# A change to a kernel

A Trainium2 kernel in raw Bass. Each change is traced through the code before it is run; then its result is given, and at the end why.

## The inputs

From the reference program:

~~~python
D_MODEL = 2048
BATCH = 1
SEQ = 256
DEPTH = 1
CHUNK = 64
Q_BLOCK = 128
HEAD_DIM = 128
SB_HEADS = 8
DN_HEADS = 8
SB_WIDTH = SB_HEADS * HEAD_DIM
DN_WIDTH = DN_HEADS * HEAD_DIM
MIX_WIDTH = SB_WIDTH + DN_WIDTH
SHORT_CONV = 4
FFN_CONV = 3
D_FF = 5632
IN_COLS = 3 * SB_WIDTH + 4 * DN_WIDTH + 2 * DN_HEADS
EPS = 1e-6
kernel_name = "sb_gdn_hybrid_convffn_block"
_drawn_inputs = setup_inputs
def setup_inputs(seed: int = 0) -> dict:
    key = jax.random.key(seed)
    ks = jax.random.split(key, 20)
    f32 = jnp.float32
    nrm = lambda k, shape, s: jax.random.normal(k, shape, f32) * s
    gain = lambda k, shape: 1.0 + 0.05 * jax.random.normal(k, shape, f32)
    dt = jnp.exp(jax.random.uniform(ks[5], (DEPTH, DN_HEADS), f32, math.log(1e-3), math.log(1e-1)))
    return {
        "x": jax.random.normal(ks[0], (BATCH, SEQ, D_MODEL), f32),
        "w_in": nrm(ks[1], (DEPTH, D_MODEL, IN_COLS), D_MODEL ** -0.5),
        "sb_out_gain": gain(ks[2], (DEPTH, HEAD_DIM)),
        "dn_conv_w": nrm(ks[3], (DEPTH, SHORT_CONV, 3 * DN_WIDTH), SHORT_CONV ** -0.5),
        "dn_a_log": jnp.log(jax.random.uniform(ks[4], (DEPTH, DN_HEADS), f32, 1.0, 16.0)),
        "dn_dt_bias": dt + jnp.log(-jnp.expm1(-dt)),
        "dn_out_gain": gain(ks[6], (DEPTH, HEAD_DIM)),
        "w_out": nrm(ks[7], (DEPTH, MIX_WIDTH, D_MODEL), MIX_WIDTH ** -0.5),
        "ln_mix_pre": gain(ks[8], (DEPTH, D_MODEL)),
        "ln_mix_post": gain(ks[9], (DEPTH, D_MODEL)),
        "w_up": nrm(ks[10], (DEPTH, D_MODEL, 2 * D_FF), D_MODEL ** -0.5),
        "ffn_conv_w": nrm(ks[11], (DEPTH, FFN_CONV, 2 * D_FF), FFN_CONV ** -0.5),
        "ffn_conv_b": nrm(ks[12], (DEPTH, 2 * D_FF), 0.01),
        "w_down": nrm(ks[13], (DEPTH, D_FF, D_MODEL), D_FF ** -0.5),
        "ln_ffn_pre": gain(ks[14], (DEPTH, D_MODEL)),
        "ln_ffn_post": gain(ks[15], (DEPTH, D_MODEL)),
    }
def setup_inputs(seed=0):
    import zlib
    import numpy as np
    out = dict(_drawn_inputs(seed))
    spreads = {}
    factors = {'dn_out_gain': 2.669, 'ffn_conv_b': 7.09}
    for name, (base, spread) in spreads.items():
        noise = np.random.default_rng([zlib.crc32(name.encode()), seed]).standard_normal(out[name].shape)
        drawn = base * np.exp(spread * noise) if base else spread * noise
        out[name] = __import__('jax').numpy.asarray(drawn.astype(out[name].dtype))
    for name, factor in factors.items():
        out[name] = (out[name] * factor).astype(out[name].dtype)
    return out
~~~

## The kernel

This version passes the check below. Parts that the changes do not touch are left out, as marked.

~~~python
from contextlib import ExitStack
import numpy as np
import concourse.bass as bass
from concourse import mybir
P = 128
T = 256
D = 2048
KT = D // P
DFF = 5632
FT = DFF // P
HEADS = 8
NJ = T // P
# ... lines 13 to 16 left out
CHUNK = 2048
RAW = 4
PIECE = CHUNK // 4
RING = 8
AHEAD = 6
BATCHES = 2
BH = HEADS // BATCHES
FEAT_GROUPS = 10
IN_GROUPS = 14
OUT_GROUPS = 4
SKIPPED = 4 * (IN_GROUPS - FEAT_GROUPS + OUT_GROUPS)
UP_STEPS = FT // GROUP
IN_CHUNKS = IN_GROUPS * 4
OUT_CHUNKS = OUT_GROUPS * 4
UP_CHUNKS = UP_STEPS * 8
NB = D // 512
DOWN_CHUNKS = NB * FT // 4
CHUNKS = IN_CHUNKS + OUT_CHUNKS + UP_CHUNKS + DOWN_CHUNKS
BASE = 16
LEVELS = 3
NBLK = P // BASE
UNITS = BH * NJ
# ... lines 39 to 55 stand in the diff
        PLACE["mask", _b, _g] = _l + 6 + _g
        PLACE["pack", _b, _g] = _l + 9 + _g
        PLACE["qt", _b, _g] = _l + 12 + _g
# ... lines 59 to 66 stand in the diff
    for _i in range(BASE):
        PLACE["row", _b, _i] = _l + 21 + _i
    for _i in range(2 * LEVELS):
        PLACE["x", 2 * LEVELS * _b + _i] = _l + 41 + 9 * _i // 4
# ... lines 71 to 91 stand in the diff
    f32r = mybir.dt.float32r
    ALU = mybir.AluOpType
    ACT = mybir.ActivationFunctionType
    ctx = ExitStack()
    with ctx:
        def sb(name, shape, dt=f32):
# ... lines 98 to 100 left out
        xfeat = sb("xfeat", [P, KT, T])
        res = xfeat[:, :, :].rearrange("p k t -> p (k t)").rearrange("p (j d) -> p j d", j=NJ)
        raw = sb("raw", [P, RAW, CHUNK])
# ... lines 104 to 106 left out
        ident = sb("ident", [P, P])
        ones = sb("ones", [P, P])
        gains = sb("gains", [P, 2, KT])
        ssq = sb("ssq", [P, 2, NJ, NB])
        stat = sb("stat", [P, 4, NJ])
# ... lines 112 to 114 left out
        gate = sb("gate", [P, 3, HEADS])
        mark = sb("mark", [P, 4])
# ... lines 117 to 119 left out
        xhl = nc.alloc_sbuf_tensor_at("xhl", [P, KT, 2, T], f32r, offset=base)
# ... lines 121 to 123 left out
        base += KT * 2 * T * 4
# ... lines 125 to 127 left out
        mix = nc.alloc_sbuf_tensor_at("mix_hl", [P, KT, 2, T], f32r, offset=base)
# ... lines 129 to 136 left out
        tmat = cut(UNITS * P).rearrange("p (u n) -> p u n", n=P)
        tmatT = cut(UNITS * P).rearrange("p (u n) -> p u n", n=P)
        ltri = cut(UNITS * P).rearrange("p (u n) -> p u n", n=P)
        qa = cut(UNITS * P).rearrange("p (u n) -> p u n", n=P)
        dm = cut(HEADS * T).rearrange("p (h t) -> p h t", t=T)
        lmask = cut(LEVELS * P).rearrange("p (l n) -> p l n", n=P)
        pos_block = cut(P)
        packed = cut(UNITS * BASE).rearrange("p (u i) -> p u i", i=BASE)
        terms = cut(UNITS * BASE).rearrange("p (u i) -> p u i", i=BASE)
        base_cols = cut(UNITS * BASE).rearrange("p (u i) -> p u i", i=BASE)
        block_row = cut(BASE)
        triu = cut(P)
        kd = cut(BH * P).rearrange("p (i n) -> p i n", n=P)
        b0 = used[0]
        xb = cut(2 * 4 * P).rearrange("p (b u n) -> p b u n", b=2, n=P)
        bb = cut(2 * 4 * P).rearrange("p (b u n) -> p b u n", b=2, n=P)
        block_l = arena[:, b0:b0 + BASE * UNITS * BASE].rearrange("p (j u i) -> p j u i", j=BASE, i=BASE)
# ... lines 154 to 159 stand in the diff
        conv = proj[:, 52:56, :]
        vtok = arena[:, 48 * T:56 * T].rearrange("p (j d) -> p j d", j=NJ)
        ztok = dm.rearrange("p h t -> p (h t)").rearrange("p (j d) -> p j d", j=NJ)
        xsq = arena[:, a0:a0 + D]
        xdiag = arena[:, a0 + D:a0 + D + T].rearrange("p (j c) -> p j c", j=NJ)
        wba = arena[:, 48 * T:48 * T + KT * 16].rearrange("p (k n) -> p k n", n=16)
        wba_hl = nc.alloc_sbuf_tensor_at("wba_hl", [P, KT, 2, 16], f32r, offset=base + 4 * 49 * T)
# ... lines 167 to 181 left out
        ps = [ctx.enter_context(nc.psum_tensor(f"bank{i}", [P, 512], f32)) for i in range(8)]
        raw_full = [sem(f"raw_full{i}") for i in range(RAW)]
        hi_ready = sem("hi_ready")
        lo_ready = sem("lo_ready")
# ... lines 186 to 190 left out
        def s(name):
            if name not in T_:
                T_[name] = sem(name)
            return T_[name]
        scratch = [nc.dram_tensor(f"base_rows{b}", (P, UNITS * BASE), f32, kind="Internal").ap() for b in range(BATCHES)]
        gate_rows = nc.dram_tensor("gate_rows", (ALL_UNITS, P), f32, kind="Internal").ap()
# ... lines 197 to 199 left out
        SO_TOK = [spb[:, i, 768:1024] for i in range(4)]
        ZB = [ps[4], ps[5], ps[6], ps[7]]
# ... lines 202 to 205 left out
        def half_columns(v, lv, side):
            w = BASE << lv
# ... lines 208 to 210 left out
        def block_n(b):
            return slice(8 * b, 8 * b + 8)
        block = ctx.enter_context(nc.Block())
        NX = 4
        @block.sync
        def _(sp):
# ... lines 217 to 223 stand in the diff
                                 ).then_inc(raw_full[slot], 16)
            for j in range(NJ):
                for b in range(2):
                    sp.wait_ge(s("y_ready"), 2 * j + b + 1)
                    sp.dma_start(out[:, j, b * 1024:(b + 1) * 1024], res[:, j, b * 1024:(b + 1) * 1024]
                                 ).then_inc(out_done, 16)
            sp.wait_ge(out_done, 64)
        @block.gpsimd
        def _(pool):
            n = [0]
            def step(ins):
                n[0] += 1
                ins.then_inc(s("pool_step"), 1)
                pool.wait_ge(s("pool_step"), n[0])
            pool.memset(ones[:, :], 1.0).then_inc(s("const_ready"), 1)
            step(pool.memset(ident[:, :], 0.0))
            pool.affine_select(out=ident[:, :], in_=ident[:, :], compare_op=ALU.not_equal, fill=1.0, base=0,
                               pattern=[[-1, P]], channel_multiplier=1).then_inc(s("const_ready"), 1)
            step(pool.memset(triu[:, :], 1.0))
            pool.affine_select(out=triu[:, :], in_=triu[:, :], compare_op=ALU.is_ge, fill=0.0, base=0,
                               pattern=[[1, P]], channel_multiplier=-1).then_inc(s("const_ready"), 1)
            step(pool.memset(pos_block[:, :], 1.0))
            m = pos_block.rearrange("p (b i) -> p b i", i=BASE)
            step(pool.affine_select(out=m, in_=m, compare_op=ALU.is_ge, fill=0.0, base=0,
                                    pattern=[[-BASE, NBLK], [0, BASE]], channel_multiplier=1))
            step(pool.affine_select(out=m, in_=m, compare_op=ALU.is_ge, fill=0.0, base=BASE - 1,
                                    pattern=[[BASE, NBLK], [0, BASE]], channel_multiplier=-1))
            for lv in range(LEVELS):
                w = BASE << lv
                na = P // (2 * w)
                m = lmask[:, lv, :].rearrange("p (a b r) -> p a b r", b=2, r=w)
                step(pool.memset(lmask[:, lv, :], 1.0))
                step(pool.affine_select(out=m, in_=m, compare_op=ALU.is_ge, fill=0.0, base=-1,
                                        pattern=[[0, na], [1, 2], [0, w]], channel_multiplier=0))
                step(pool.affine_select(out=m, in_=m, compare_op=ALU.is_ge, fill=0.0, base=0,
# ... lines 259 to 261 left out
            at = [-1]
            def follow(place):
                while at[0] < place:
                    at[0] += 1
                    g, j = divmod(at[0] - 13, 16)
                    if j < GROUP and 0 <= g < FEAT_GROUPS:
                        n_ = 4 * g + j
                        pool.wait_ge(bank_free, n_ + 5)
                        if n_ == 0:
                            pool.wait_ge(s("x_scale"), 1)
                        tile = proj[:, GROUP_TILE[g] + j, :]
                        query = 1 if 32 <= GROUP_TILE[g] < 40 else 0
                        pool.tensor_tensor(tile, tile, token_scale[:, query, :], ALU.mult).then_inc(s("scaled"), 1)
            def each(v):
                return v.rearrange("p (a c) -> p a c", a=1).to_broadcast([P, 4, P])
            def level_b(i):
# ... lines 278 to 280 left out
                if r < 2:
                    pool.wait_ge(s("base_row"), BASE * (b + 1))
# ... lines 283 to 300 left out
            def z_gain(b):
                for j in range(NJ):
                    pool.wait_ge(s("tok_evac"), 4 + 2 * b + j + 1)
                    v = ztok[:, j, 512 * b:512 * b + 512].rearrange("p (a c) -> p a c", c=P)
                    pool.tensor_tensor(v, v, each(hgains[:, 1, :]), ALU.mult).then_inc(s("z_gain"), 1)
            for b in range(BATCHES):
# ... lines 307 to 309 left out
                pool.affine_select(out=d, in_=d, compare_op=ALU.is_ge, fill=0.0, base=0,
                                   pattern=[[0, UNITS], [1, P]], channel_multiplier=-1).then_inc(s("dmask"), 1)
# ... lines 312 to 319 left out
                for g in range(2):
                    follow(PLACE["spread", b, g])
                    pool.wait_ge(s("base_row"), BASE * (b + 1))
                    pool.tensor_tensor(
# ... lines 324 to 326 left out
                        ALU.mult).then_inc(s("spread"), 1)
# ... lines 328 to 330 left out
            pool.wait_ge(s("b_ready"), 2 * LEVELS * BATCHES)
# ... lines 332 to 345 left out
            pool.wait_ge(s("zturn_mm"), 2 * BATCHES)
            pool.wait_ge(s("ot_mm"), HEADS)
# ... lines 348 to 350 left out
            def up_scale(g):
                for q in range(GROUP):
                    pool.wait_ge(bank_free, g * 4 + (q + 5 - SKIPPED))
                    tile = fhist[:, q, 2:2 + T]
                    pool.tensor_tensor(tile, tile, token_scale[:, 0, :], ALU.mult).then_inc(s("up_scaled"), 1)
# ... lines 356 to 370 left out
        def _(act_e):
            def split(g, i):
                slot, quarter = (i // 4) % RAW, i % 4
                if quarter == 0:
                    act_e.wait_ge(raw_full[slot], (g + i // 16) * 16 + 16)
# ... lines 376 to 378 left out
            def halves(n, j, b, used):
                act_e.wait_ge(piece_used, used)
                act_e.wait_ge(bank_free, n + 1)
                nc.scalar.activation(halfs[j % 4], ps[b][:, T:2 * T], ACT.Copy).then_inc(half_ready, 1)
# ... lines 383 to 393 left out
            act_e.dma_start(gate[:, 0:2, :], dn_gate).then_inc(s("gate_in"), 16)
            act_e.dma_start(hgains[:, :, :], head_gains).then_inc(s("small_in"), 16)
            def token_evac(g):
                n_ = g - FEAT_GROUPS
                for j in range(NJ):
# ... lines 399 to 402 left out
                    dst, func = (vtok, ACT.Copy) if n_ < 2 else (ztok, ACT.Silu)
                    nc.scalar.activation(dst[:, j, 512 * (n_ % 2):512 * (n_ % 2) + 512], ps[token_banks(g)[j]][:, :], func,
                                         scale=stat[:, 3, j:j + 1]).then_inc(s("tok_evac"), 1)
            at = [-1]
            def follow(place):
                while at[0] < place:
                    at[0] += 1
                    p = at[0]
                    g, r = divmod(p, 16)
                    if p < 16 * IN_GROUPS:
                        split(g, AHEAD + r)
                    if (p - 13) % 16 < GROUP and 13 <= p < 16 * FEAT_GROUPS + 1:
                        group_halves((p - 13) // 16, (p - 13) % 16, 0)
                    if 1 <= g <= CONV_GROUPS:
                        if r + 1 in CONV_AT[g - 1]:
                            conv_first(g - 1, CONV_AT[g - 1].index(r + 1))
                        if r == SILU_AT[g - 1]:
                            t0 = GROUP_TILE[g - 1]
                            act_e.wait_ge(s("conv_done"), 4 * g)
                            nc.scalar.activation(proj[:, t0:t0 + 4, :], conv[:, :, :], ACT.Silu).then_inc(s("silu_done"), 1)
                    if r == 0 and g > FEAT_GROUPS:
                        token_evac(g - 1)
            def conv_first(c, j):
# ... lines 426 to 428 left out
                    act_e.wait_ge(s("silu_done"), c)
                nc.scalar.activation(conv[:, j, :], proj[:, t, :], ACT.Copy, scale=dcw[:, 3, t:t + 1]
                                     ).then_inc(s("conv_first"), 1)
            def input_hi(q):
                act_e.wait_ge(s(f"x_in{q}"), 16)
# ... lines 434 to 439 stand in the diff
                split(0, i)
            input_hi(1)
            split(0, 4)
            split(0, 5)
            input_hi(2)
# ... lines 445 to 447 left out
            act_e.wait_ge(s("xn_lo"), KT)
            act_e.dma_start(res, x_tok).then_inc(s("x_tok_in"), 16)
            act_e.dma_start(fcw[:, :, :], ffn_cw).then_inc(s("ffn_in"), 16)
            act_e.dma_start(fcb[:, :], ffn_cb).then_inc(s("ffn_in"), 16)
            act_e.wait_ge(s("wba_in"), 16)
            nc.scalar.activation(wba_hl[:, :, 0, :], wba[:, :, :], ACT.Copy).then_inc(s("wba_hi"), 1)
            follow(12)
            act_e.wait_ge(s("x_tok_in"), 16)
# ... lines 456 to 461 stand in the diff
            n = [0]
            def step(ins):
                n[0] += 1
                ins.then_inc(s("act_step"), 1)
                act_e.wait_ge(s("act_step"), n[0])
            follow(PLACE["stat"] + 2)
            act_e.wait_ge(s("ba_sb"), 1)
            act_e.wait_ge(s("gate_in"), 16)
            nc.scalar.activation(gate[:, 2, :], gate[:, 0, :], ACT.Exp).then_inc(s("gate_act"), 1)
            nc.scalar.activation(col[:, BETA, :], col[:, B_RAW, :], ACT.Exp, scale=-1.0).then_inc(s("gate_act"), 1)
# ... lines 472 to 489 stand in the diff
                act_e.wait_ge(s("ddiff"), h0 + BH)
                nc.scalar.activation(dm[:, h0:h0 + BH, :], dm[:, h0:h0 + BH, :], ACT.Exp).then_inc(s("dexp"), 1)
                for g in range(2):
                    follow(PLACE["kt", b, g] + 1)
                    act_e.wait_ge(s("kt_mm"), 2 * b + g + 1)
# ... lines 495 to 497 left out
                    for r in range(4):
                        u = 4 * g + r
                        tile = ps[4 + g][:, r * P:(r + 1) * P]
                        if r % 2 == 0:
                            nc.scalar.activation(kd[:, u // 2, :], tile, ACT.Copy, scale=c_(KE, 8 * b + u))
                        ins = nc.scalar.activation(qa[:, u, :], tile, ACT.Square, accum_out=c_(KK, 8 * b + u))
                    ins.then_inc(s("kt_sb"), 1)
# ... lines 505 to 524 stand in the diff
                                                   accum_out=c_(QQ, 8 * b + u))
                    ins.then_inc(s("qt_sb"), 1)
                for g in range(2):
                    follow(PLACE["vt", b, g] + 1)
                    act_e.wait_ge(s("vt_mm"), 2 * b + g + 1)
                    act_e.wait_ge(s("k_root"), b + 1)
                    for r in range(4):
                        u = 4 * g + r
                        h, j = h0 + u // 2, u % 2
                        ins = nc.scalar.activation(proj[:, 16 + h, j * P:(j + 1) * P], ps[6 + g][:, r * P:(r + 1) * P],
                                                   ACT.Copy, scale=c_(KN, 8 * b + u))
                    ins.then_inc(s("vt_sb"), 1)
                for g in range(2):
                    follow(PLACE["turn", b, g] + 1)
                    act_e.wait_ge(s("turned"), 2 * b + g + 1)
                    nc.scalar.activation(flat(tmat[:, 4 * g:4 * g + 4, :]), ps[4 + g][:, :], ACT.Copy
                                         ).then_inc(s("t_base"), 1)
                for i in range(2 * LEVELS * b, 2 * LEVELS * (b + 1)):
# ... lines 543 to 546 left out
                    nc.scalar.activation(xb[:, i % 2, :, :], ps[4][:, :] if i % 2 == 0 else ps[5][:, :], ACT.Copy
                                         ).then_inc(s("x_sb"), 1)
                def scaled_columns(dst, bank, name, j, done):
                    for i in range(BH):
                        cs = slice(i * P, (i + 1) * P)
                        ins = nc.scalar.activation(dst(i), bank[:, cs], ACT.Copy, scale=c_(name, 8 * b + 2 * i + j))
# ... lines 553 to 558 left out
                nc.scalar.activation(state, ps[5][:, :], ACT.Copy).then_inc(s("s_sb"), 1)
# ... lines 560 to 599 left out
            def sb_hi(h):
                follow(PLACE["ot", h] + 1)
                act_e.wait_ge(s("ot_mm"), h + 1)
                nc.scalar.activation(mix[:, 4 + h, 0, :], ZB[h % BH][:, T:2 * T], ACT.Copy).then_inc(s("sb_hi"), 1)
            def z_hi(b, g):
                act_e.wait_ge(s("zturn_mm"), 2 * b + g + 1)
                slot = (12 if b else 0) + 2 * g
                nc.scalar.activation(mix[:, slot:slot + 2, 0, :],
                                     ps[2 * b + g].rearrange("p (i t) -> p i t", t=T), ACT.Copy).then_inc(s("z_hi"), 1)
# ... lines 609 to 630 left out
            act_e.wait_ge(s("av_mm"), HEADS)
# ... lines 632 to 634 left out
            def out_squares(c):
                for j in range(NJ):
                    if j == 0:
                        act_e.wait_ge(s("tok_mm"), IN_GROUPS - FEAT_GROUPS + c + 1)
                    else:
                        act_e.wait_ge(piece_used, RING + 16 * (IN_GROUPS + c + 1))
# ... lines 641 to 652 left out
            nc.scalar.activation(stat[:, 0, :], stat[:, 0, :], ACT.Sqrt).then_inc(s("row_root"), 1)
# ... lines 654 to 669 left out
            for j in range(NJ):
                nc.scalar.activation(hsq[:, j, :], res[:, j, :], ACT.Square, accum_out=stat[:, 1, j:j + 1]).then_inc(s("h_sq"), 1)
            slots(UG, 8, 13)
            act_e.wait_ge(s("row_inv"), 3)
            nc.scalar.activation(stat[:, 1, :], stat[:, 1, :], ACT.Sqrt).then_inc(s("row_root"), 1)
# ... lines 675 to 681 left out
            def act_hi(i, q):
                act_e.wait_ge(s("prod_ready"), i * 4 + (q + 5))
                nc.scalar.activation(act[:, bass.ds(i * 4 + q, 1), 0, :].rearrange("p a t -> p (a t)"),
                                     prod[:, q % 2, :], ACT.Copy).then_inc(s("act_hi"), 1)
# ... lines 686 to 704 left out
            def down_squares(c):
                for j in range(NJ):
                    if j == 0:
                        act_e.wait_ge(s("tok_mm"), IN_GROUPS - FEAT_GROUPS + OUT_GROUPS + c + 1)
# ... lines 709 to 730 left out
            nc.scalar.activation(stat[:, 2, :], stat[:, 2, :], ACT.Sqrt).then_inc(s("row_root"), 1)
        @block.vector
        def _(dve):
            V = nc.vector
            n = [0]
            def step(ins):
                n[0] += 1
                ins.then_inc(s("dve_step"), 1)
                dve.wait_ge(s("dve_step"), n[0])
            def split(g, i):
                slot, quarter = (i // 4) % RAW, i % 4
                dve.wait_ge(hi_ready, g * 16 + (i + 1))
                V.tensor_tensor(w_lo[:, i % RING, :], raw[:, slot, quarter * PIECE:(quarter + 1) * PIECE],
                                w_hi[:, i % RING, :].bitcast(f32), ALU.subtract).then_inc(lo_ready, 1)
            def added(n_, j, b, out_):
                dve.wait_ge(half_ready, n_ + 1)
                return V.tensor_tensor(out_, ps[b][:, 0:T], halfs[j % 4], ALU.add).then_inc(bank_free, 1)
            V.memset(mark[:, 0:1], 0.0).then_inc(bank_free, 4)
            V.memset(mark[:, 1:2], 0.0).then_inc(piece_used, RING)
            at = [-1]
# ... lines 751 to 760 left out
            def follow(place):
                while at[0] < place:
                    at[0] += 1
                    p = at[0]
                    g, r = divmod(p, 16)
                    if p < 16 * IN_GROUPS:
                        split(g, AHEAD + r)
                    if (p - 13) % 16 < GROUP and 13 <= p < 16 * FEAT_GROUPS + 1:
                        g_, j = divmod(p - 13, 16)
                        added(4 * g_ + j, j, j, proj[:, GROUP_TILE[g_] + j, :])
                    if 1 <= g <= CONV_GROUPS and r in CONV_AT[g - 1]:
                        conv_tile(g - 1, CONV_AT[g - 1].index(r))
            def input_lo(q):
                for k in range(4 * q, 4 * q + 4):
                    dve.wait_ge(s("xn_hi"), k + 1)
                    V.scalar_tensor_tensor(xhl[:, k, 1, :], xfeat[:, k, :], gains[:, 0, k:k + 1],
                                           xhl[:, k, 0, :].bitcast(f32), ALU.mult, ALU.subtract).then_inc(s("xn_lo"), 1)
# ... lines 778 to 788 left out
            V.tensor_tensor(wba_hl[:, :, 1, :], wba[:, :, :], wba_hl[:, :, 0, :].bitcast(f32), ALU.subtract
                            ).then_inc(s("wba_lo"), 1)
            dve.wait_ge(s("const_ready"), 2)
            step(V.tensor_reduce(block_row, ident[:, :].rearrange("p (b i) -> p i b", i=BASE),
                                 mybir.AxisListType.X, ALU.add))
            follow(12)
            dve.wait_ge(s("x_sq"), NJ)
            step(V.tensor_scalar(stat[:, 3, :], stat[:, 3, :], 1.0 / D, EPS, ALU.mult, ALU.add))
            V.reciprocal(stat[:, 3, :], stat[:, 3, :]).then_inc(s("row_inv"), 1)
            follow(14)
# ... lines 799 to 823 stand in the diff
            dve.wait_ge(s("gate_act"), 3)
            step(V.scalar_tensor_tensor(col[:, GATE, :], col[:, A_RAW, :], 0.0, col[:, LN_A, :], ALU.max, ALU.add))
            V.scalar_tensor_tensor(by_head(GATE), by_head(GATE), -1.0, per_head(gate[:, 2, :]), ALU.mult, ALU.mult
                                   ).then_inc(s("g_col"), 1)
            follow(PLACE["gcum"])
            dve.wait_ge(s("gcum_mm"), 1)
            step(V.tensor_copy(col[:, GCUM, :], ps[6][:, 0:16]))
            V.tensor_tensor(col[:, KE, :], ps[6][:, 16:32], col[:, GCUM, :], ALU.subtract).then_inc(s("ke_arg"), 1)
            follow(PLACE["grow"])
            dve.wait_ge(s("grow_mm"), 1)
            V.tensor_copy(grow, ps[6][0:ALL_UNITS, 2 * P:3 * P]).then_inc(s("grow_sb"), 1)
            for b in range(BATCHES):
                h0 = BH * b
                for h in range(h0, h0 + BH):
                    follow(PLACE["dm", h])
                    dve.wait_ge(s("dm_in"), 16)
                    for j in range(NJ):
# ... lines 841 to 847 stand in the diff
                step(V.reciprocal(col[:, CPOS, bn], col[:, KN, bn]))
                step(V.tensor_tensor(col[:, CPOS, bn], col[:, CPOS, bn], col[:, BETA, bn], ALU.mult))
                V.tensor_scalar(col[:, CNEG, bn], col[:, CPOS, bn], -1.0, None, ALU.mult).then_inc(s("k_norm"), 1)
                for g in range(2):
                    follow(PLACE["low", b, g])
# ... lines 853 to 855 left out
                    for r in range(4):
                        u = 4 * g + r
                        h, j = h0 + u // 2, u % 2
                        ins = V.scalar_tensor_tensor(ltri[:, u, :], ps[6 + g][:, r * P:(r + 1) * P], c_(CNEG, 8 * b + u),
                                                     dm[:, h, j * P:(j + 1) * P], ALU.mult, ALU.mult)
                    ins.then_inc(s("low_ready"), 1)
                for g in range(2):
                    follow(PLACE["qa", b, g])
                    dve.wait_ge(s("qk_mm"), 2 * b + g + 1)
                    V.tensor_tensor(qa[:, 4 * g:4 * g + 4, :].rearrange("p u n -> p (u n)"), ps[4 + g][:, :],
                                    dm[:, h0 + 2 * g:h0 + 2 * g + 2, :].rearrange("p h t -> p (h t)"), ALU.mult
                                    ).then_inc(s("qa_ready"), 1)
                for g in range(2):
                    follow(PLACE["pack", b, g])
                    dve.wait_ge(s("masked"), 2 * b + g + 1)
                    V.tensor_reduce(packed[:, 4 * g:4 * g + 4, :],
                                    tmat[:, 4 * g:4 * g + 4, :].rearrange("p u (b i) -> p u i b", i=BASE),
                                    mybir.AxisListType.X, ALU.add).then_inc(s("packed"), 1)
                eye_row = block_row.rearrange("p (a i) -> p a i", a=1).to_broadcast([P, UNITS, BASE])
# ... lines 875 to 877 left out
                step(V.tensor_copy(terms[:, :, :], eye_row))
                for i in range(1, BASE):
# ... lines 880 to 884 left out
                    dve.wait_ge(s("base_row"), BASE * b + i)
                    step(V.tensor_tensor(terms[:, :, 0:i], block_l.rearrange("p j u i -> p i u j")[:, i, :, 0:i],
                                         base_cols[:, :, 0:i], ALU.mult))
                    V.tensor_reduce(base_cols[:, :, i:i + 1].rearrange("p u o -> p (u o)"), terms[:, :, 0:i + 1],
                                    mybir.AxisListType.X, ALU.add).then_inc(s("base_row"), 1)
                i0 = 2 * LEVELS * b
                for i in range(i0, i0 + 2 * LEVELS):
# ... lines 892 to 895 left out
                    for side, t_ in enumerate((tmat, tmatT)):
# ... lines 897 to 900 left out
                        ins = V.tensor_tensor(v, v, y, ALU.add)
# ... lines 902 to 907 left out
                for i in range(BH):
                    v = proj[:, 16 + h0 + i, P:T]
                    ins = V.scalar_tensor_tensor(v, ps[6][:, i * P:(i + 1) * P], c_(NEG_EG, 8 * b + 2 * i + 1), v,
# ... lines 911 to 918 left out
                V.tensor_tensor(v, v, ps[6].rearrange("p (i n) -> p i n", n=P), ALU.add).then_inc(s("o1_sb"), 1)
# ... lines 920 to 928 left out
            def z_mix(b):
                dve.wait_ge(s("z_gain"), 2 * b + 2)
                dve.wait_ge(s("o_root"), b + 1)
                for u in range(UNITS):
                    h, j = BH * b + u // 2, u % 2
                    ins = V.scalar_tensor_tensor(otok[b][:, u, :], otok[b][:, u, :], c_(RS, 8 * b + u),
# ... lines 935 to 942 left out
            for r in range(BATCHES):
# ... lines 944 to 956 left out
                for h in heads:
                    for j in range(NJ):
                        js = slice(j * P, (j + 1) * P)
                        ins = V.scalar_tensor_tensor(SO_TOK[h % BH][:, js], ZB[h % BH][:, js], c_(SO, 2 * h + j),
# ... lines 961 to 981 left out
            def residual(src, row, j, a_, b_, ready):
                v, r_ = src[:, j, a_:b_], res[:, j, a_:b_]
                V.scalar_tensor_tensor(r_, v, stat[:, row, j:j + 1], r_, ALU.mult, ALU.add).then_inc(s(ready), 1)
# ... lines 985 to 996 left out
            dve.wait_ge(s("z_mm"), HEADS)
# ... lines 998 to 1035 left out
            for j in range(NJ):
                V.tensor_scalar(diag[:, j, :], ident[:, :], stat[:, 1, j:j + 1], None, ALU.mult).then_inc(s("h_diag"), 1)
# ... lines 1038 to 1046 left out
            def ffn_conv(i, part, q):
# ... lines 1048 to 1052 left out
                dve.wait_ge(s("up_scaled"), i * 8 + (4 * part + q + 1))
                col = bass.ds(i * 4 + (part * FT + q), 1)
                for k in range(3):
# ... lines 1056 to 1058 left out
                    else:
                        dve.wait_ge(s("fconv_step"), i * 24 + (12 * part + 3 * q + k))
                        ins = V.scalar_tensor_tensor(fconv[:, b, :], src, fcw[:, k, col], fconv[:, b, :],
# ... lines 1062 to 1082 left out
            V.memset(mark[:, 0:1], 0.0).then_inc(s("gelu_done"), 2)
            V.memset(mark[:, 1:2], 0.0).then_inc(s("prod_ready"), 4)
            V.memset(mark[:, 2:3], 0.0).then_inc(s("act_lo"), 2)
# ... lines 1086 to 1116 left out
        def _(pe):
            M = nc.tensor.matmul
            def tile_piece(g, r, skipped):
                q, j = divmod(r, GROUP)
                pe.wait_ge(lo_ready, g * 16 + (r + 1))
                if q == 0:
                    pe.wait_ge(bank_free, g * 4 + (j + 1 - skipped))
                for kk in range(CHUNK_K):
                    k = CHUNK_K * q + kk
                    w = slice(kk * P, (kk + 1) * P)
                    M(ps[j][:, :], w_hi[:, r % RING, w], xhl[:, k, :, :].rearrange("p a t -> p (a t)"),
                      start=(k == 0), stop=False, skip_group_check=True)
                    last = M(ps[j][:, 0:T], w_lo[:, r % RING, w], xhl[:, k, 0, :],
                             start=False, stop=(k == KT - 1), skip_group_check=True)
                last.then_inc(piece_used, 1)
# ... lines 1132 to 1134 left out
            def token_piece(p, hl, banks, first, last_):
                pe.wait_ge(lo_ready, p + 1)
                for j in range(NJ):
                    bank, t = ps[banks[j]], slice(j * P, (j + 1) * P)
                    M(bank[:, :], hl[:, 0, t], w_hi[:, p % RING, :], start=first, stop=False, skip_group_check=True)
                    M(bank[:, :], hl[:, 0, t], w_lo[:, p % RING, :], start=False, stop=False, skip_group_check=True)
                    ins = M(bank[:, :], hl[:, 1, t], w_hi[:, p % RING, :], start=False, stop=last_,
                            skip_group_check=True)
# ... lines 1143 to 1145 left out
            at = [0]
            def follow(place):
                while at[0] < min(place, 16 * IN_GROUPS):
                    g, r = divmod(at[0], 16)
                    at[0] += 1
                    if g == 0 and r % 4 == 0:
                        pe.wait_ge(s("xn_lo"), r + 4)
                    if g < FEAT_GROUPS:
                        tile_piece(g, r, 0)
                        continue
                    if r == 0 and g < FEAT_GROUPS + 2:
                        pe.wait_ge(bank_free, 4 * FEAT_GROUPS + 2 + 2 * (g - FEAT_GROUPS))
# ... lines 1158 to 1173 stand in the diff
            M(ps[4][:, 0:T], ones[:, :], xdiag.rearrange("p j c -> p (j c)"), start=True, stop=True).then_inc(s("x_sum"), 1)
            follow(PLACE["gcum"])
            pe.wait_ge(s("const_ready"), 3)
            pe.wait_ge(s("g_col"), 1)
            M(ps[6][:, 0:16], triu[:, :], col[:, GATE, :], start=True, stop=True)
            M(ps[6][:, 16:32], ones[:, :], col[:, GATE, :], start=True, stop=True).then_inc(s("gcum_mm"), 1)
            follow(PLACE["grow"])
            pe.wait_ge(s("const_ready"), 2)
            pe.wait_ge(s("ke_arg"), 1)
            nc.tensor.transpose(ps[6][0:ALL_UNITS, 2 * P:3 * P], col[:, GCUM, :], ident[:, :]).then_inc(s("grow_mm"), 1)
            def turn(src, bank, done):
                for r in range(4):
                    last = nc.tensor.transpose(bank[:, r * P:(r + 1) * P], src(r), ident[:, :])
                last.then_inc(s(done), 1)
            def x_mm(i):
# ... lines 1189 to 1198 left out
                for u in range(4):
                    last = M(ps[4 + g][:, u * P:(u + 1) * P], bb[:, g, u, :], tmat[:, 4 * g + u, :],
                             start=True, stop=True)
                last.then_inc(s("x_mm"), 1)
            def y_mm(i):
# ... lines 1204 to 1209 left out
                for u in range(4):
                    c = slice(u * half_, (u + 1) * half_)
                    if lv < LEVELS - 1:
                        M(ps[6 + g][:, 0:T][:, c].rearrange("p (a r) -> p a r", r=BASE << lv), tmatT[:, 4 * g + u, :],
                          half_columns(xb[:, g, u, :], lv, 0), start=True, stop=True)
                    last = M(ps[6 + g][:, T:2 * T][:, c].rearrange("p (a r) -> p a r", r=BASE << lv), xb[:, g, u, :],
                             half_columns(tmatT[:, 4 * g + u, :], lv, 1), start=True, stop=True)
                last.then_inc(s("y_mm"), 1)
            def each_head(bank, lhs, rhs, done):
                for i in range(BH):
                    last = M(bank[:, i * P:(i + 1) * P], lhs(i), rhs(i), start=True, stop=True)
                last.then_inc(s(done), 1)
            for b in range(BATCHES):
# ... lines 1223 to 1226 left out
                    return proj[:, 8 * kind + h, j * P:(j + 1) * P]
                for g in range(2):
                    follow(PLACE["kt", b, g])
                    pe.wait_ge(s("silu_done"), 3 * b + 2)
                    if b:
                        pe.wait_ge(s("v1_sb" if g else "o0_sb"), b)
# ... lines 1233 to 1238 stand in the diff
                    elif g == 0:
                        pe.wait_ge(s("grow_sb"), 1)
                    for r in range(4):
                        k_ = chunk(1, 4 * g + r)
                        last = M(ps[6 + g][:, r * P:(r + 1) * P], k_, k_, start=True, stop=True)
                    last.then_inc(s("a_mm"), 1)
                for g in range(2):
                    follow(PLACE["qk", b, g])
                    pe.wait_ge(s("kt_sb"), 2 * b + g + 1)
                    for r in range(4):
                        u = 4 * g + r
                        last = M(ps[4 + g][:, r * P:(r + 1) * P], chunk(1, u), chunk(0, u), start=True, stop=True)
                    last.then_inc(s("qk_mm"), 1)
# ... lines 1252 to 1270 left out
                def part(v):
# ... lines 1272 to 1290 left out
            def sb_z(h):
# ... lines 1292 to 1296 left out
                M(zb[:, T:T + P], proj[:, 40 + h, P:T], proj[:, 32 + h, P:T], start=False, stop=True,
                  skip_group_check=True).then_inc(s("z_mm"), 1)
# ... lines 1299 to 1306 left out
            def sb_av(h):
# ... lines 1308 to 1313 left out
                M(zb[:, P:T], at_[:, T:T + P], vtok[:, 1, hs], start=False, stop=True).then_inc(s("av_mm"), 1)
            def sb_ot(h):
                follow(PLACE["ot", h])
                pe.wait_ge(s("so_tok"), h + 1)
                for j in range(NJ):
                    js = slice(j * P, (j + 1) * P)
                    last = nc.tensor.transpose(ZB[h % BH][:, T + j * P:T + (j + 1) * P], SO_TOK[h % BH][:, js], ident[:, :])
                last.then_inc(s("ot_mm"), 1)
# ... lines 1322 to 1326 left out
            pe.wait_ge(s("o0_sb"), BATCHES)
            pe.wait_ge(s("v1_sb"), BATCHES)
            pe.wait_ge(s("o1_sb"), BATCHES)
            pe.wait_ge(s("qs_sb"), BATCHES)
# ... lines 1331 to 1366 left out
            def hidden_t(c):
# ... lines 1368 to 1370 left out
                for i in range(2):
                    if c < 2:
                        pe.wait_ge(s("m_evac"), 2 * c + 6)
                    for kk in range(2):
                        for j in range(NJ):
                            k = 4 * c + 2 * i + kk
                            last = nc.tensor.transpose(ps[4 + 2 * (c % 2) + i][:, (2 * kk + j) * P:(2 * kk + j + 1) * P],
                                                       res[:, j, k * P:(k + 1) * P], ident[:, :])
                    last.then_inc(s("ht_mm"), 1)
# ... lines 1380 to 1459 left out
~~~

## The check

Each version is built for the chip and then run in the instruction-level simulator with its race detector on. The run must end, and the outputs must be finite and agree with the reference within bounds. A version can fail by a data race, a semaphore race, a deadlock, NaN or inf, wrong values, a read of memory that it has not written, or a refusal by the build. The simulator fills memory that was never written with NaN and refuses most reads of bytes that still belong to an earlier tile. The race detector takes semaphore waits and drains, with what follows from them, as order. Queue order serves between TensorE's matmuls and transposes, except in the row-tile case below; on another engine it does not order a compute instruction's write after an earlier compute instruction's read, whatever the distance. It also counts as data races, when nothing orders them, two engines on one PSUM bank and 32-partition quadrant, reads included; two matmuls from different row tiles of one tiling mode into one bank and quadrant; and two Pool instructions in which different Q7 cores both read or both write the same 16 partitions, the cores being counted from each operand's start partition. A wait on an engine's compute instruction covers its earlier compute instructions. Most reads of SBUF or PSUM bytes last written under another tensor's name are refused, padding included.

## Change 1, to the kernel above

~~~diff
--- before.py
+++ after.py
@@ -39,17 +39,17 @@
 ALL_UNITS = HEADS * NJ
 GROUP_TILE = [0, 8, 16, 4, 12, 20, 32, 36, 40, 44]
 CONV_GROUPS = 6
-SILU_AT = [11, 10, 10, 15, 15, 15]
+SILU_AT = [11, 9, 10, 15, 15, 15]
 CONV_AT = [(4, 6, 8, 9)] + [(1, 3, 5, 7)] * 2 + [(1, 5, 9, 13)] * 3
 def token_banks(g):
     return (2 * (g % 2), 2 * (g % 2) + 1)
 def down_bank(c, j):
     return (4 + 2 * c + j) % 8
-PLACE = {"ba": 14, "stat": 18, "gcum": 24, "grow": 26, "gload": 28}
-for _b, _l in enumerate((44, 112)):
+PLACE = {"ba": 9, "ba_turn": 16, "stat": 18, "gate": 22, "gcum": 26, "grow": 28}
+for _b, _l in enumerate((44, 114)):
     for _g in range(2):
         PLACE["kt", _b, _g] = _l + _g
-        PLACE["kk", _b, _g] = _l + _g
+        PLACE["kk", _b, _g] = _l + 2 + _g
         PLACE["low", _b, _g] = _l + 4 + _g
         PLACE["qk", _b, _g] = _l + 5 + _g
         PLACE["qa", _b, _g] = _l + 7 + _g
@@ -59,8 +59,6 @@
         PLACE["vt", _b, _g] = _l + 15 + _g
         PLACE["spread", _b, _g] = _l + 38
         PLACE["turn", _b, _g] = _l + 39 + _g
-    PLACE["store", _b] = _l + 11
-    PLACE["load", _b] = _l + 13
     for _i in range(4):
         PLACE["dm", BH * _b + _i] = _l - 6 + _i
     PLACE["dexp", _b] = _l - 2
@@ -71,21 +69,19 @@
         PLACE["y", 2 * LEVELS * _b + _i] = _l + 44 + 9 * _i // 4
     for _name, _n in (("z0", 57), ("s", 59), ("o0", 59), ("ks", 61), ("qs", 61), ("z1", 63), ("o1", 65), ("rs", 67)):
         PLACE[_name, _b] = _l + _n
-SB_PLACE = 181
+SB_PLACE = 183
 for _r in range(BATCHES):
-    _s = SB_PLACE + 19 * _r
+    _s = SB_PLACE + 20 * _r
     for _i in range(BH):
         PLACE["z", BH * _r + _i] = _s + _i // 2
         PLACE["sp", BH * _r + _i] = _s + 2 + _i
-        PLACE["c", BH * _r + _i] = _s + 7 + _i // 2
-        PLACE["av", BH * _r + _i] = _s + 11 + _i // 2
-        PLACE["ot", BH * _r + _i] = _s + 16 + _i // 2
+        PLACE["c", BH * _r + _i] = _s + 8 + _i // 2
+        PLACE["av", BH * _r + _i] = _s + 12 + _i // 2
+        PLACE["ot", BH * _r + _i] = _s + 17 + _i // 2
     PLACE["ln", _r] = _s + 4
-    PLACE["att", _r] = _s + 8
-    PLACE["sq", _r] = _s + 12
-    PLACE["norm", _r] = _s + 13
-PLACE["zmix", 0] = 211
-PLACE["zturn", 0] = 214
+    PLACE["norm", _r] = _s + 14
+PLACE["zmix", 0] = 212
+PLACE["zturn", 0] = 215
 def hybrid_block_kernel(nc, x, x_tok, wts, w_ba, pre_gains, post_gains, head_gains, dn_conv, dn_gate, ffn_cw, ffn_cb,
                         out):
     f32 = mybir.dt.float32
@@ -154,6 +150,7 @@
         osb = cut(UNITS * P).rearrange("p (u n) -> p u n", n=P)
         otok = [osb, bb.rearrange("p b u n -> p (b u) n")]
         squares = xb.rearrange("p b u n -> p (b u) n")
+        ba_both = xb.rearrange("p b u n -> p (b u n)")[0:32, 0:T]
         grow = cut(P)[0:ALL_UNITS, :]
         hgains = cut(2 * P).rearrange("p (a n) -> p a n", n=P)
         col = cut(18 * ALL_UNITS).rearrange("p (a n) -> p a n", n=ALL_UNITS)
@@ -217,7 +214,33 @@
             for q in range(NX):
                 sp.dma_start(xfeat[:, 4 * q:4 * q + 4, :], x[:, 4 * q:4 * q + 4, :]).then_inc(s(f"x_in{q}"), 16)
                 sp.dma_start(raw[:, q, :], wts[q, :, :]).then_inc(raw_full[q], 16)
-            with sp.Fori(1, CHUNKS // RAW) as i:
+            at = [NX]
+            def follow(place):
+                while at[0] < min((place + 8) // 4 + RAW - 1, IN_CHUNKS):
+                    c = at[0]
+                    at[0] += 1
+                    sp.wait_ge(lo_ready, 4 * (c + 1 - RAW))
+                    sp.dma_start(raw[:, c % RAW, :], wts[c, :, :]).then_inc(raw_full[c % RAW], 16)
+            follow(PLACE["grow"])
+            sp.wait_ge(s("grow_sb"), 1)
+            sp.dma_start(gate_rows, grow).then_inc(s("gate_rows_in"), 16)
+            sp.wait_ge(s("gate_rows_in"), 16)
+            sp.dma_start(dm.rearrange("p h t -> p (h t)"),
+                         gate_rows.rearrange("(a n) t -> a (n t)", a=1).to_broadcast([P, HEADS * T])
+                         ).then_inc(s("dm_in"), 16)
+            for b in range(BATCHES):
+                follow(PLACE["pack", b, 1])
+                sp.wait_ge(s("packed"), 2 * b + 2)
+                sp.dma_start(scratch[b], packed.rearrange("p u i -> p (u i)")).then_inc(s("scratch_in"), 16)
+                sp.wait_ge(s("scratch_in"), 16 * (b + 1))
+                for jh in range(2):
+                    rows_ = slice(jh * BASE // 2, (jh + 1) * BASE // 2)
+                    sp.dma_start(block_l[:, rows_].rearrange("p j u i -> p (j u i)"),
+                                 scratch[b].rearrange("(n j) (o x) -> n o j x", j=BASE, o=1)[:, :, rows_, :].rearrange(
+                                     "n o j x -> n o (j x)").to_broadcast([NBLK, BASE, BASE * UNITS * BASE // 2])
+                                 ).then_inc(s(f"block_in{jh}"), 16)
+            follow(16 * IN_GROUPS)
+            with sp.Fori(IN_CHUNKS // RAW, CHUNKS // RAW) as i:
                 for slot in range(RAW):
                     sp.wait_ge(lo_ready, i * (4 * RAW) + 4 * (slot + 1 - RAW))
                     sp.dma_start(raw[:, slot, :], wts[bass.ds(i * RAW + slot, 1), :, :].rearrange("a p n -> p (a n)")
@@ -434,6 +457,8 @@
                 for k in range(4 * q, 4 * q + 4):
                     nc.scalar.activation(xhl[:, k, 0, :], xfeat[:, k, :], ACT.Copy, scale=gains[:, 0, k:k + 1]
                                          ).then_inc(s("xn_hi"), 1)
+            act_e.wait_ge(s("const_ready"), 1)
+            nc.scalar.activation(mark[:, 2:3], ones[:, 0:1], ACT.Copy)
             act_e.wait_ge(s("gains_in"), 16)
             input_hi(0)
             for i in range(4):
@@ -456,6 +481,7 @@
             for j in range(NJ):
                 if j:
                     act_e.wait_ge(s("x_sq"), j)
+                follow(12 + j)
                 nc.scalar.activation(xsq, res[:, j, :], ACT.Square, accum_out=stat[:, 3, j:j + 1]).then_inc(s("x_sq"), 1)
             act_e.wait_ge(s("row_inv"), 1)
             nc.scalar.activation(stat[:, 3, :], stat[:, 3, :], ACT.Sqrt).then_inc(s("row_root"), 1)
@@ -472,18 +498,10 @@
             step(nc.scalar.activation(col[:, E_A, :], col[:, A_RAW, :], ACT.Abs))
             step(nc.scalar.activation(col[:, E_A, :], col[:, E_A, :], ACT.Exp, scale=-1.0))
             nc.scalar.activation(col[:, LN_A, :], col[:, E_A, :], ACT.Ln, bias=1.0).then_inc(s("gate_act"), 1)
-            follow(PLACE["gcum"] + 2)
+            follow(PLACE["gcum"] + 1)
             act_e.wait_ge(s("ke_arg"), 1)
             nc.scalar.activation(col[:, EG, :], col[:, GCUM, :], ACT.Exp).then_inc(s("gate_col"), 1)
             nc.scalar.activation(col[:, KE, :], col[:, KE, :], ACT.Exp).then_inc(s("gate_col"), 1)
-            follow(PLACE["grow"] + 1)
-            act_e.wait_ge(s("grow_sb"), 1)
-            act_e.dma_start(gate_rows, grow).then_inc(s("gate_rows_in"), 16)
-            follow(PLACE["gload"] + 1)
-            act_e.wait_ge(s("gate_rows_in"), 16)
-            act_e.dma_start(dm.rearrange("p h t -> p (h t)"),
-                            gate_rows.rearrange("(a n) t -> a (n t)", a=1).to_broadcast([P, HEADS * T])
-                            ).then_inc(s("dm_in"), 16)
             for b in range(BATCHES):
                 h0 = BH * b
                 follow(PLACE["dexp", b] - 1)
@@ -505,20 +523,10 @@
                 follow(PLACE["qa", b, 1])
                 act_e.wait_ge(s("k_norm"), b + 1)
                 nc.scalar.activation(col[:, KN, block_n(b)], col[:, KN, block_n(b)], ACT.Sqrt).then_inc(s("k_root"), 1)
-                follow(PLACE["store", b])
-                act_e.wait_ge(s("packed"), 2 * b + 2)
-                act_e.dma_start(scratch[b], packed.rearrange("p u i -> p (u i)")).then_inc(s("scratch_in"), 16)
-                follow(PLACE["load", b])
-                act_e.wait_ge(s("scratch_in"), 16 * (b + 1))
-                for jh in range(2):
-                    rows_ = slice(jh * BASE // 2, (jh + 1) * BASE // 2)
-                    act_e.dma_start(block_l[:, rows_].rearrange("p j u i -> p (j u i)"),
-                                    scratch[b].rearrange("(n j) (o x) -> n o j x", j=BASE, o=1)[:, :, rows_, :].rearrange(
-                                        "n o j x -> n o (j x)").to_broadcast([NBLK, BASE, BASE * UNITS * BASE // 2])
-                                    ).then_inc(s(f"block_in{jh}"), 16)
                 for g in range(2):
                     follow(PLACE["qt", b, g] + 1)
                     act_e.wait_ge(s("qt_mm"), 2 * b + g + 1)
+                    act_e.wait_ge(s("packed"), 2 * b + g + 1)
                     for r in range(4):
                         u = 4 * g + r
                         ins = nc.scalar.activation(tmat[:, u, :], ps[4 + g][:, r * P:(r + 1) * P], ACT.Square,
@@ -799,25 +807,28 @@
             dve.wait_ge(s("row_root"), 1)
             for j in range(NJ):
                 V.tensor_scalar(xdiag[:, j, :], ident[:, :], stat[:, 3, j:j + 1], None, ALU.mult).then_inc(s("x_diag"), 1)
+            dve.wait_ge(s("ba_mm"), 1)
+            step(V.tensor_copy(ba_both, ps[5][0:32, 0:T]))
+            V.tensor_tensor(ba_both[0:16, :], ba_both[0:16, :], ps[5][0:16, T:2 * T], ALU.add).then_inc(s("ba_sum"), 1)
             follow(PLACE["stat"])
             dve.wait_ge(s("x_sum"), 1)
             V.tensor_copy(token_scale[:, 0, :], ps[4][:, 0:T])
             V.tensor_scalar(token_scale[:, 1, :], ps[4][:, 0:T], QSCALE, None, ALU.mult).then_inc(s("x_scale"), 1)
             dve.wait_ge(s("gate_in"), 16)
-            dve.wait_ge(s("ba_mm"), 1)
+            dve.wait_ge(s("ba_turn"), 1)
             logit = col[:, B_RAW:B_RAW + 2, :].rearrange("p x (h j) -> p (x h) j", j=NJ)
             part = col[:, E_A:E_A + 2, :].rearrange("p x (h j) -> p (x h) j", j=NJ)
             for j in range(NJ):
-                step(V.tensor_scalar(part[:, :, j], ps[5][:, 64 * j + 16:64 * j + 32], stat[:, 3, j:j + 1], None, ALU.mult))
+                step(V.tensor_scalar(part[:, :, j], ps[6][:, 64 * j + 16:64 * j + 32], stat[:, 3, j:j + 1], None, ALU.mult))
             for j in range(NJ):
-                step(V.scalar_tensor_tensor(logit[:, :, j], ps[5][:, 64 * j:64 * j + 16], stat[:, 3, j:j + 1],
+                step(V.scalar_tensor_tensor(logit[:, :, j], ps[6][:, 64 * j:64 * j + 16], stat[:, 3, j:j + 1],
                                             part[:, :, j], ALU.mult, ALU.add))
             def per_head(v):
                 return v.rearrange("p (h o) -> p h o", o=1).to_broadcast([P, HEADS, NJ])
             def by_head(name):
                 return col[:, name, :].rearrange("p (h j) -> p h j", j=NJ)
             V.tensor_tensor(by_head(A_RAW), by_head(A_RAW), per_head(gate[:, 1, :]), ALU.add).then_inc(s("ba_sb"), 1)
-            follow(PLACE["gcum"] - 2)
+            follow(PLACE["gate"])
             dve.wait_ge(s("gate_act"), 2)
             step(V.tensor_scalar(col[:, BETA, :], col[:, BETA, :], 1.0, None, ALU.add))
             step(V.reciprocal(col[:, BETA, :], col[:, BETA, :]))
@@ -841,7 +852,7 @@
                         v = dm[:, h, j * P:(j + 1) * P]
                         ins = V.tensor_scalar(v, v, c_(GCUM, 2 * h + j), 0.0, ALU.subtract, ALU.min)
                     ins.then_inc(s("ddiff"), 1)
-                follow(PLACE["kk", b, 1] + 2)
+                follow(PLACE["kt", b, 1] + 2)
                 bn = block_n(b)
                 dve.wait_ge(s("kt_sb"), 2 * b + 2)
                 step(V.tensor_scalar(col[:, KN, bn], col[:, KK, bn], EPS, None, ALU.add))
@@ -1158,16 +1169,21 @@
                     elif r == 0:
                         pe.wait_ge(s("tok_evac"), 2 * (g - FEAT_GROUPS - 1))
                     token_piece(16 * g + r, xhl[:, r, :, :], token_banks(g), r == 0, r == KT - 1)
-            follow(PLACE["ba"])
-            pe.wait_ge(s("wba_lo"), 1)
+            for q in range(4):
+                follow(PLACE["ba"] + q)
+                pe.wait_ge(s("xn_lo"), 4 * q + 4)
+                pe.wait_ge(s("wba_lo"), 1)
+                for k in range(4 * q, 4 * q + 4):
+                    last = M(ps[5][0:32, :], wba_hl[:, k, :, :].rearrange("p a n -> p (a n)"),
+                             xhl[:, k, :, :].rearrange("p a t -> p (a t)"), start=(k == 0), stop=(k == KT - 1),
+                             skip_group_check=True)
+            last.then_inc(s("ba_mm"), 1)
+            follow(PLACE["ba_turn"])
+            pe.wait_ge(s("ba_sum"), 1)
+            pe.wait_ge(s("const_ready"), 2)
             for j in range(NJ):
-                js = slice(j * P, (j + 1) * P)
-                for k in range(KT):
-                    M(ps[5][:, 64 * j:64 * j + 32], xhl[:, k, 0, js], wba_hl[:, k, :, :].rearrange("p a n -> p (a n)"),
-                      start=(k == 0), stop=False, skip_group_check=True)
-                    last = M(ps[5][:, 64 * j:64 * j + 16], xhl[:, k, 1, js], wba_hl[:, k, 0, :],
-                             start=False, stop=(k == KT - 1), skip_group_check=True)
-            last.then_inc(s("ba_mm"), 1)
+                last = nc.tensor.transpose(ps[6][:, 64 * j:64 * j + 32], ba_both[:, j * P:(j + 1) * P], ident[0:32, 0:32])
+            last.then_inc(s("ba_turn"), 1)
             follow(PLACE["stat"])
             pe.wait_ge(s("const_ready"), 1)
             pe.wait_ge(s("x_diag"), NJ)
@@ -1233,6 +1249,7 @@
                     else:
                         pe.wait_ge(s("ba_sb" if g else "x_scale"), 1)
                     turn(lambda r: chunk(1, 4 * g + r), ps[4 + g], "kt_mm")
+                for g in range(2):
                     follow(PLACE["kk", b, g])
                     if b:
                         pe.wait_ge(s("qs_sb" if g else "o1_sb"), b)
~~~

### Trace

1. Hunks in order.
 - PLACE table: `ba` 9, new `ba_turn` 16, `gate` 22, `gcum` 26, `grow` 28; `kk` moves to `_l + 2 + _g`; batch 1 starts at 114; `SILU_AT[1]` becomes 9; `store`, `load`, `gload`, `att`, `sq` go; SB rounds start at 183 and 203.
 - `ba_both`: 32 partitions by 256 over `xb`.
 - SP: prefetches chunks 4..55 unrolled, takes over `gate_rows`, `dm`, `scratch` and `block_l` DMAs; its Fori starts at 14.
 - ACT: a warm-up write to `mark[:, 2:3]`, `follow(12 + j)`, four DMA groups removed, a `packed` wait before the `tmat` squares.
 - DVE: `ba_sum` from bank 5, logits from bank 6.
 - PE: ba product with weights stationary, two transposes, and kt/kk split into two loops.

2. SP counts. IN_CHUNKS is 56. Chunk 4 waits `lo_ready` 4*(4+1-4)=4, and the old Fori at i=1, slot 0 gave 16-12=4. Chunk 55 waits 208. The new Fori at i=14, slot 0 is chunk 56 and waits 224-12=212, which is 4*53. The sequence of chunks and waits is continuous; `raw_full` slots still rise by 16 in order.

3. Can SP stall the others while it waits? `follow(28)` loads chunks below 36//4+3=12. DVE at 28 needs piece 34, chunk 8; ACT going on to 41 needs piece 47, chunk 11. Chunk 11 waits `lo_ready` 32, piece 31, DVE place 25, before `grow_sb`. `follow(54)` loads below 18; chunk 17 waits 56, piece 55, place 49, before the pack at 54. Batch 1: `follow(124)` loads below 36, chunk 35 waits 128, place 121. `grow_sb` and `packed` need no later chunk. No cycle through SP.

4. Startup on ACT. `follow(13)` before the second square splits piece 19: slot 3 was piece 11's, and PE finishes 0..11 by `follow(12)`. It also evacuates tile 0, which needs piece 12. PE issues that in `follow(16)`, after ba matmuls that wait only for `xn_lo` 16 and `wba_lo`. DVE produces `wba_lo` before its `follow(12)`, which supplies lo pieces through 18. So `x_sq` reaches 2.

5. `ba_turn` on PE at 16 waits `ba_sum`. DVE gets there after `follow(14)`, needing hi piece 20 and half 2, both from ACT at p=14 inside `follow(20)`. Those need pieces 12 and 13 used, done by PE. PE then runs 16 and 17 with `bank_free` 5 and 6, which DVE gives at p=13 and 14. ACT at p=20 needs piece 18 used; PE goes on to 26 after `x_sum`. ACT conv at p=19 relies on scaling behind `x_scale`, which DVE gives at place 18. This closes.

6. `gate`, `gcum`. DVE `follow(22)` needs ACT p=21,22; ACT issues them in `follow(27)` after its gate activations, which need only `ba_sb`. ACT at p=27 splits piece 33, needing piece 25 used: PE does 0..25 before `gcum`, exactly enough. The silu at p=27 needs `conv_done` 4, from DVE places 20, 22, 24, 25; DVE reaches 26 after `g_col`, which hangs on ACT work already issued. Tight but acyclic.

7. `SILU_AT[1]=9`: p=41 lies in ACT `follow(41)`. It needs `conv_done` 8, DVE places 33..39. DVE waits `dm_in` at 38, which comes from SP after `grow_sb`, not ACT. ACT splits piece 47 first, so DVE can pass 41 too. In batch 0 ACT `follow(112)` has the silu of p=111 needing conv at 109; DVE reaches 109 without that silu.

8. Ba arithmetic. `wba_hl[:, k]` gives 32 columns: rows 0:16 are high weights, 16:32 low. `xhl[:, k]` gives 512 columns, x high then x low. Bank 5, rows 0:32, is one full 2 KiB bank, `start` at k=0 over 512 columns. DVE copies [0:32, 0:256] and adds rows 0:16 of columns 256:512: wh·xh+wh·xl, with wl·xh in rows 16:32. The old sum had the same three products. The transposes put tokens on partitions in bank 6 at 64j..64j+31; logits read 0:16 and 16:32 there. The values agree.

9. Legality. The add takes one SBUF and one PSUM input, as the Trainium skill's PSUM page requires of VectorE (at most one tensor from PSUM). Each transpose contracts 32 partitions with `ident[0:32, 0:32]`, after `const_ready` 2 and `ba_sum`; both use the same row tile. Growth in space is nil.

10. Is bank 6 contended? PE writes it before `ba_turn`, DVE reads after, and `gcum` waits `g_col`, which follows those DVE steps. Bank 5's next writer, kt g=1, waits `ba_sb`, later than both ba reads. Closed.

11. `ba_both` lies under `block_l`. The SP load waits `packed` 2, after DVE waited `ba_turn`, so PE's read is ordered. For batch 1, could SP overwrite live `xb`, `bb` or `squares`? `packed` 4 comes from DVE after `kt_sb` 4, an ACT instruction behind batch 0's ACT writes, and after the batch-0 `y_mm` consumption, so PE reads are done. Half loads use separate semaphores.

12. ACT squares now write `tmat[0:4]` after `packed` 2b+1 and the other half after 2b+2, matching the readers' halves. `packed` itself is rewritten only after DVE consumed the block loads behind `scratch_in`.

13. kt before kk. In batch 1, kt banks 4 and 5 wait `o0_sb` and `v1_sb`, kk banks 6 and 7 wait `o1_sb` and `qs_sb`. The visible users fit for bank 6 (`o1_sb`); lines naming the banks for `v1_sb` and `qs_sb` are left out. ACT's rewrite of `qa` and `kd` follows `kt_mm`, which covers PE's earlier reads.

14. `mark[:, 2:3]` by ACT, later memset by DVE: any intervening ACT wait covers it. `ones` is ready at `const_ready` 1. Removed keys have no printed use. SB round 2 ends at `ot` 221, below 224; its z at 203 follows `sb_hi` at 201..202.

15. No fault has followed. The riskiest new access is SP's load into `block_l` over `xb`, closed by `sp.wait_ge(s("packed"), 2 * b + 2)`; the tightest schedule is ACT at 27, closed by PE having used piece 25. The forecast is a pass, with some doubt left in the unseen bank assignments.

Verdict before the run: it passes the check (chance of passing: 82 in 100).

### Result

The version passed the check. It also gave the right result on a Trainium2 chip.

## Why change 1 passed

A near version failed with a data race:

~~~text
RaceCondition: Single-core race (core 0)
WRITE(arena_53) without proper synchronization with prior op READ(arena_53) which is DVE instruction #168, but this WRITE is only synchronized with DVE instructions through #161.
Prior Instruction I-3051 : DVE TensorReduce wait:S[masked]>=1 out=[dt.float32@arena_53_set+20992:[[26286, 128], [1, 64]]] in=[dt.float32@arena_53_set+14336:[[26286, 128], [128, 4], [1, 16], [16, 8]]] op=AluOpType.add axis=AxisListType.X  update:S[packed]++1
[cut]
~~~

From that version to this one:

~~~diff
--- before.py
+++ after.py
@@ -527,4 +527,5 @@
                     follow(PLACE["qt", b, g] + 1)
                     act_e.wait_ge(s("qt_mm"), 2 * b + g + 1)
+                    act_e.wait_ge(s("packed"), 2 * b + g + 1)
                     for r in range(4):
                         u = 4 * g + r
~~~

The change moves the `scratch` store from ACT to SP, and ACT's only printed wait on `packed`, `act_e.wait_ge(s("packed"), 2 * b + 2)`, goes with it. ACT later overwrites `tmat[:, u, :]` with throwaway squares, while DVE's `V.tensor_reduce(packed...` reads the masked `tmat`. In the kernel before the change, the store's wait stood ahead of those squares on ACT and protected them. Here the added `act_e.wait_ge(s("packed"), 2 * b + g + 1)` does: the squares for units 4g to 4g+3 follow the reduction of the same four units.

The near version differs only by lacking that line. Its message names the earlier read, a TensorReduce over four 128-wide units that waits `masked>=1` and raises `packed`, so it is b=0, g=0. The later write is not named; it is likely the first ACT square into `tmat`. It was ordered with DVE only through #161, while the read is #168, so `qt_mm` and the earlier waits did not cover the reduction.

The deciding rule comes from the check's statement and the message: only semaphore waits, drains and what follows from them order two engines. The skill's overview likewise says that the engines synchronise only through semaphores. The near version on a chip is not run; this version was right there.

The trace in hindsight. Step 12 decided it: it pairs the squares on `tmat[0:4]` with `packed` 2b+1 and the other half with 2b+2, the order whose absence raced. Recounted: SP waits 4, 208 and 212; chunk bounds 12, 18 and 36; piece 33 at place 27 needing piece 25; the silu at 41. Step 15 ranks the `block_l` load as riskiest, while the near run shows the `tmat` squares to be exposed; step 12 had closed those. Step 13 rests on left-out lines for banks 4, 5 and 7, step 12 on left-out lines for the `block_in` wait, and step 11 partly on unseen users of `xb` and `bb`. The pass settles these doubts for the check, and the chip's right result shows no harm there.

To carry over. When a DMA moves to another queue with its wait, list what the old engine does afterwards to buffers the awaited instruction read, and check that some wait still orders each overwrite.
